# A change to a kernel

A Trainium2 kernel in raw Bass. Each change is traced through the code before it is run; then its result is given, and at the end why.

## The inputs

From the reference program:

~~~python
D_MODEL = 1024
BATCH = 1
SEQ = 256
DEPTH = 1
N_MEM = 256
EPS = 1e-6
S5_WIDTH = D_MODEL // 2
S5_GROUP = 16
S5_GROUPS = S5_WIDTH // S5_GROUP
S5_STATE = 64
DT_MIN = 1e-3
DT_MAX = 1e-1
M_WIDTH = D_MODEL // 2
M_HEADS = 4
M_HEAD_DIM = M_WIDTH // M_HEADS
M_CONV = 4
M_CHUNK = 128
X_HEADS = 4
X_HEAD_DIM = D_MODEL // X_HEADS
D_FF = ((8 * D_MODEL // 3 + 255) // 256) * 256
FFN_CONV = 3
IN_WIDTHS = (S5_WIDTH, M_WIDTH, M_WIDTH, M_WIDTH, M_WIDTH, M_HEADS, M_HEADS, 2 * D_MODEL)
IN_WIDTH = sum(IN_WIDTHS)
DEPTH_2 = 2
Q_BLOCK = 128
LN_EPS = 1e-5
RMS_EPS = 1e-5
N_BUCKETS = 32
MAX_DISTANCE = 2048
N_BIAS_COLS = 16
A_HEADS = 4
A_QK = 64
A_V = 128
B_PAIRS = ((128, 1), (512, 4), (2048, 16))
B_HEADS = 4
B_DIM = 64
C_HEADS = 8
C_KV_GROUPS = 2
C_DIM = 64
CMP_LEN = 32
CMP_STRIDE = 16
CMP_HIDDEN = 256
SLC_BLOCK = 64
SLC_TOP_N = 16
SLC_Q_CHUNK = 32
WIN_SIZE = 512
D_HEADS = 8
D_Q_LORA = 384
D_KV_LORA = 256
D_NOPE = 64
D_ROPE = 32
D_V = 64
ROPE_THETA = 10000.0
CONV_W = 3
def setup_inputs(seed=0):
    out = dict(first_inputs(seed))
    for name, value in second_inputs(seed + 1).items():
        if name != "x":
            out[name + "_2"] = value
    return out
def setup_inputs(seed=0):
    import zlib
    import numpy as np
    out = dict(_drawn_inputs(seed))
    spreads = {}
    factors = {'s5_lam_re': 64.0,
     's5_lam_im': 41.72,
     's5_b_re': 60.504,
     's5_b_im': 59.528,
     's5_c_re': 58.384,
     's5_c_im': 59.496,
     's5_log_dt': 43.184,
     's5_b_glu': 8.0,
     'm_conv_b': 8.0,
     'm_b_i': 8.0,
     'm_norm_g': 4.997,
     'b_gate': 8.0,
     'x_norm_g': 8.0,
     'mem_norm_g': 8.0,
     'f_norm_g': 3.629,
     'f_conv_b': 7.372,
     'ev_lambda_2': 3.395,
     'ev_subln_2': 8.0,
     'od_cmp_pe_2': 8.0,
     'od_q_norm_2': 8.0,
     'od_kv_norm_2': 8.0,
     'ffn_conv_b_2': 8.0}
    for name, (base, spread) in spreads.items():
        noise = np.random.default_rng([zlib.crc32(name.encode()), seed]).standard_normal(out[name].shape)
        drawn = base * np.exp(spread * noise) if base else spread * noise
        out[name] = jnp.asarray(drawn.astype(out[name].dtype))
    for name, factor in factors.items():
        out[name] = (out[name] * factor).astype(out[name].dtype)
    return out
~~~

## The kernel

This version passes the check below. Parts that the changes do not touch are left out, as marked.

~~~python
import math
from contextlib import ExitStack
import concourse.bass as bass
from concourse import mybir
F32 = mybir.dt.float32
F32R = mybir.dt.float32r
BF16 = mybir.dt.bfloat16
I32 = mybir.dt.int32
ACT = mybir.ActivationFunctionType
ALU = mybir.AluOpType
AX = mybir.AxisListType
P = 128
SEQ, D, NT, KD = 256, 1024, 2, 8
# ... lines 14 to 30 left out
VECS = [
    [("mix_norm_g", 8), ("x_norm_g", 8), ("mem_norm_g", 8), ("f_norm_g", 8), ("m_conv_w", 32), ("m_conv_b", 8),
     ("s5_b_glu", 4), ("s5_d", 4), ("m_norm_g", 4), ("b_gate", 16), ("ev_subln_2", 1), ("od_q_norm_2", 3),
# ... lines 34 to 50 left out
    def at(self, n):
        return self.h, n
# ... lines 53 to 62 left out
class Kernel:
    def __init__(self, nc, ins, out):
        self.nc, self.I, self.out = nc, ins, out
        self.T, self.A, self.V, self.G, self.S = nc.tensor, nc.scalar, nc.vector, nc.gpsimd, nc.sync
# ... lines 67 to 97 left out
    def setup_memory(self):
        nc = self.nc
        self.X = self.sb("X", [P, NT, D])[:, :, :]
        self.hT = self.sb("hT", [P, KD, SEQ])[:, :, :]
        self.rowsb = self.sb("rowsb", [P, 2, D])
# ... lines 103 to 108 left out
        self.memT = self.early.enter_context(nc.sbuf_tensor("memT", [P, KD, SEQ], F32))[:, :, :]
# ... lines 110 to 146 left out
    def take(self, *banks):
        for b in banks:
            if self.bank_free[b] is not None:
# ... lines 150 to 155 left out
    def fill(self, b, by, also=()):
        self.fills[b] += 1
        f = (b, self.fills[b], by.last())
        for a in (b, *also):
            self.bank_free[a] = self.drained(f)
# ... lines 161 to 163 left out
    def drained(self, fill):
        return self.s_drained[fill[0]].at(fill[1])
    def drain(self, eng, ins, fill):
        ins.then_inc(self.s_drained[fill[0]].h, 1)
        eng.wait_ge(*self.drained(fill))
# ... lines 169 to 171 left out
    def act_rms(self, src, dst, scratch, ss, second=None):
        A = self.A
        self.a1(A.activation(scratch, src[:, 0, :], ACT.Square, accum_out=ss[:, 0:1]))
        if second is not None:
# ... lines 176 to 178 left out
        if dst is not None:
# ... lines 180 to 188 left out
        V = self.V
# ... lines 190 to 203 left out
    def pe_transposes(self, src, kt=KD, banks=TAIL):
        T, out = self.T, []
        for k0 in range(0, kt, 2):
            b = self.next_bank(banks)
            self.take(b)
            for kk in range(min(2, kt - k0)):
                for t in range(NT):
                    mm = T.transpose(self.ps[:, b, (2 * kk + t) * P:(2 * kk + t + 1) * P],
                                     src[:, t, (k0 + kk) * P:(k0 + kk + 1) * P], self.ident)
            out.append(self.filled(mm, b))
        return out
    def act_drain_gain(self, fills, dst, gain, kt=KD):
        A = self.A
        for i, k0 in enumerate(range(0, kt, 2)):
            if k0 % 4 == 0:
                continue
            A.wait_ge(*self.full(fills[i]))
            n = min(2, kt - k0)
            for kk in range(n):
                src = self.ps[:, fills[i][0], kk * SEQ:(kk + 1) * SEQ]
                ins = A.activation(dst[:, k0 + kk, :], src, ACT.Copy, scale=self.col(gain, k0 + kk))
                if kk == n - 1:
                    self.drain(A, ins, fills[i])
                else:
                    self.a1(ins)
    def dve_drain_gain(self, fills, dst, gain, kt=KD):
        V = self.V
        for i, k0 in enumerate(range(0, kt, 2)):
            if k0 % 4:
                continue
            V.wait_ge(*self.full(fills[i]))
            n = min(2, kt - k0)
            for kk in range(n):
                src = self.ps[:, fills[i][0], kk * SEQ:(kk + 1) * SEQ]
                ins = V.tensor_scalar(dst[:, k0 + kk, :], src, self.col(gain, k0 + kk), None, ALU.mult)
                if kk == n - 1:
                    self.drain(V, ins, fills[i])
                else:
                    self.v1(ins)
    def dve_drain_plain(self, fills, dst, kt=KD):
        V = self.V
        for i, k0 in enumerate(range(0, kt, 2)):
            V.wait_ge(*self.full(fills[i]))
            self.drain(V, V.tensor_copy(dst[:, k0:k0 + 2, :], self.ps[:, fills[i][0], :].rearrange("p (a n) -> p a n", a=2)), fills[i])
    def pe_wait_drained(self, fills):
        for f in fills:
            self.T.wait_ge(*self.drained(f))
    def block1_memory(self):
# ... lines 252 to 254 left out
        self.W1, self.W1scr = p(8192, NT, D), p(10240, D)
# ... lines 256 to 261 left out
        self.uT, self.yS, self.yM = p(15408, 4, SEQ), p(16432, 4, SEQ), p(17456, 4, SEQ)
        self.qkp = p(18480, 8, SEQ + 3)
        self.va, self.o = p(20552, 2, H4, 132), p(21608, 2, 512)
        self.gates, self.memscr = p(22632, 16, SEQ), p(22632, D)
# ... lines 266 to 269 left out
        self.vX = self.hT.rearrange("p k n -> p (k n)").rearrange("p (t d) -> p t d", t=NT)
# ... lines 271 to 275 left out
        self.gif = self.sm(16).rearrange("p (c n) -> p c n", c=2)
    def early_units(self):
        I = self.I
        w_in, wkv = I["w_in"][0], I["x_wkv"][0]
        hT, mT = self.hT, self.memT
        u = [("F", w_in, 512, hT, KD, 256, 256)]
        u += [("T", w_in, 2560, hT, KD, 8, 8)]
        u += [("F", w_in, 512 + c * 256, hT, KD, 256, 256) for c in range(1, 4)]
        u += [("F", w_in, c * 256, hT, KD, 256, 256) for c in range(2)]
        u += [("T", w_in, 1536 + c * 256, hT, KD, 256, 256) for c in range(2)]
# ... lines 286 to 293 stand in the diff
        self.eu = u
        self.eu_fills = [None] * len(u)
    def sync_loads(self):
        S, I = self.S, self.I
        S.dma_start(self.X[:, 0, :], I["x"][0, 0:P]).then_inc(*self.s_x0.inc(16))
        S.dma_start(self.X[:, 1, :], I["x"][0, P:2 * P]).then_inc(*self.s_x1.inc(16))
        S.dma_start(self.cst[:, :], I["cst"]).then_inc(*self.s_cst.inc(16))
        chunk = lambda a: a.rearrange("(m c) -> m c", c=P)
        flat = {
            "m_conv_w": I["m_conv_w"][0].rearrange("j (m c) -> (j m) c", c=P),
# ... lines 304 to 327 left out
    def sync_block1(self):
        S, I = self.S, self.I
        for u in range(1, 7):
            self.sync_ring(u)
        S.dma_start(self.MEM, I["mem"][0].rearrange("(t p) d -> p t d", p=P)).then_inc(*self.s_mem.inc(16))
        for u in range(7, len(self.eu)):
            self.sync_ring(u)
    def ring_view(self, u):
        _, _, _, _, k, per, _ = self.eu[u]
        return shaped(self.ring[:, u % RING, 0:k * per], (k, per))
    def sync_ring(self, u):
        kind, w, c0, _, k, per, n = self.eu[u]
        s = u % RING
        if u >= RING:
# ... lines 342 to 348 stand in the diff
        T.wait_ge(*self.s_ring[u % RING].next("T", 16))
        fills, halves = [], max(1, per // 256)
        apart = u == len(self.eu) - 1
        for hh in range(halves):
            b = self.next_bank()
            self.take(b)
            for j in range(2):
                if apart and j:
                    fills.append(self.filled(mm, b))
                    b = self.next_bank()
# ... lines 359 to 364 stand in the diff
                    else:
                        mm = T.matmul(o, xT[:, kk, j * P:(j + 1) * P], v[:, kk, hh * 256:hh * 256 + n],
                                      start=kk == 0, stop=kk == k - 1)
            fills.append(self.filled(mm, b))
        self.eu_fills[u] = fills
    def unit_bank(self, u, hh=0):
        b = self.eu_fills[u][hh][0]
        n = self.eu[u][6]
        return self.ps[:, b, 0:2 * n].rearrange("p (a n) -> p a n", a=2)
    def pe_block1(self):
        T, ps = self.T, self.ps
        s5 = self.s5sem
# ... lines 377 to 387 left out
        self.h1_fills = self.pe_transposes(self.W1)
        T.wait_ge(*s5["ld"].next("T"))
        self.ld_fill = self.filled(T.transpose(ps[:, 2, 0:S5N], self.LD[0:S5N, :], self.ident[0:S5N, 0:S5N]), 2)
        self.pe_wait_drained(self.h1_fills[-2:])
        self.bu_fills, self.s5y_fills = [], []
        for u in (0, 1, 2):
            self.pe_unit(u)
        self.pe_s5_b()
        self.pe_unit(3)
        self.pe_mlstm_sums()
# ... lines 398 to 439 stand in the diff
            self.pe_unit(u)
# ... lines 441 to 448 stand in the diff
            self.T.matmul(self.ps[:, b, :], self.zb[:, 0:P], self.zb[:, :], start=True, stop=True)
    def pe_s5_b(self):
        T, ps = self.T, self.ps
        T.wait_ge(*self.s_s5in.at(8 * 16))
        self.bt_fills = []
        for i in range(2):
            self.take(i)
            for c4 in range(4):
                mm = T.transpose(ps[:, i, c4 * P:(c4 + 1) * P],
                                 self.Bf[i][:, 4 * c4:4 * c4 + 4, :].rearrange("p n h -> p (n h)"), self.ident)
            self.bt_fills.append(self.filled(mm, i))
    def pe_s5_c(self):
        T, ps = self.T, self.ps
# ... lines 462 to 467 left out
    def pe_s5_in(self, c4):
        self.take(0, 1, 2, 3)
        for i in range(2):
            for m in range(4):
                mm = self.T.matmul(self.ps[:, m, i * 256:i * 256 + 256], self.BT[i][32 * m:32 * m + 32, c4, :],
                                   self.uT[32 * m:32 * m + 32, c4, :], start=True, stop=True, tile_position=(32 * m, 0))
        self.bu_fills.append(self.filled(mm, 3, also=(0, 1, 2)))
    def pe_s5_out(self, c4):
        T = self.T
        T.wait_ge(*self.s5sem["x"].next("T"))
        b = self.next_bank()
        self.take(b)
        for i in range(2):
            for m in range(4):
                mm = T.matmul(self.ps[32 * m:32 * m + 32, b, 0:256], self.Cs[i][:, 4 * c4 + m, :], self.W5[5 + i][:, m, :],
                              start=i == 0, stop=i == 1, tile_position=(0, 32 * m))
        self.s5y_fills.append(self.filled(mm, b))
    def pe_mlstm_sums(self):
        T, ps = self.T, self.ps
# ... lines 487 to 493 left out
        T, ps = self.T, self.ps
# ... lines 495 to 499 left out
    def pe_mlstm_scores(self):
        T, ps, m = self.T, self.ps, self.mls
# ... lines 502 to 504 left out
        self.pe_wait_drained([self.eu_fills[7][0]])
# ... lines 506 to 515 left out
    def pe_mlstm_turn(self):
        T, ps = self.T, self.ps
        self.pe_wait_drained([self.kt_fill, self.eu_fills[8][0]])
# ... lines 519 to 530 left out
        T, ps = self.T, self.ps
# ... lines 532 to 546 left out
    def act_copy_unit(self, u, dst):
        f = self.eu_fills[u][0]
        self.A.wait_ge(*self.full(f))
        self.drain(self.A, self.A.copy(dst, self.unit_bank(u)), f)
    def act_block1(self):
# ... lines 552 to 557 left out
        A.wait_ge(*self.drained(self.vec_fills[1]))
        self.act_drain_gain(self.h1_fills, self.hT, "mix_norm_g")
        self.act_copy_unit(0, self.qkp[:, 0:2, 3:])
        self.act_copy_unit(1, self.gif)
        self.act_mlstm_decay()
        self.act_copy_unit(2, self.qkp[:, 2:4, 3:])
        self.act_silu(0)
        self.act_silu(1)
        self.act_copy_unit(3, self.qkp[:, 4:6, 3:])
        self.act_silu(2)
        self.act_silu(3)
        self.act_copy_unit(4, self.qkp[:, 6:8, 3:])
        self.act_silu(4)
        self.act_silu(5)
        self.act_mlstm_exp()
        self.act_copy_unit(5, self.uT[:, 0:2, :])
        self.act_silu(6)
        self.act_silu(7)
        self.act_copy_unit(6, self.uT[:, 2:4, :])
        self.act_fill_unit(7)
        A.wait_ge(*self.s_mem.at(16))
        self.act_rms(self.MEM, self.MEM, self.memscr, self.ss_mem)
        self.act_fill_unit(8)
        A.wait_ge(*self.full(self.st_fill))
        self.drain(A, A.copy(self.ST.rearrange("p n s -> p (n s)"), ps[:, 0:2, :].rearrange("p c n -> p (c n)")), self.st_fill)
        self.act_drain_gain(self.mem_fills, self.memT, "mem_norm_g")
        self.act_fill_unit(9)
        A.wait_ge(*self.mls["num"].next("A"))
        self.done(A, A.activation(self.den, self.N[:, :, 128], ACT.Abs), self.mls["absden"])
        self.act_fill_unit(10)
# ... lines 588 to 617 stand in the diff
        bank = self.unit_bank(u)
        if u < 9:
            A.wait_ge(*self.full(f))
            dst = self.va[:, :, 2 * (u - 7):2 * (u - 7) + 2, 0:P]
            self.a1(A.copy(dst[:, 0], bank[:, 0].rearrange("p (h d) -> p h d", h=2)))
            self.drain(A, A.copy(dst[:, 1], bank[:, 1].rearrange("p (h d) -> p h d", h=2)), f)
        elif u < 11:
            A.wait_ge(*self.full(f))
            self.drain(A, A.activation(self.o[:, :, (u - 9) * 256:(u - 8) * 256], bank, ACT.Sigmoid), f)
        elif u < 19:
            m = 2 * (u - 11)
            A.wait_ge(*self.full(f))
            self.a1(A.activation(self.gates[:, m, :], bank[:, 0, :], ACT.Sigmoid, bias=self.col("b_gate", m)))
            self.drain(A, A.activation(self.gates[:, m + 1, :], bank[:, 1, :], ACT.Sigmoid, bias=self.col("b_gate", m + 1)), f)
# ... lines 632 to 638 stand in the diff
        self.a1(A.activation(self.lse, self.fx, ACT.Abs))
        self.a1(A.activation(self.lse, self.lse, ACT.Exp, scale=-1.0))
        self.done(A, A.activation(self.lse, self.lse, ACT.Ln, bias=1.0), m["lse"])
    def act_mlstm_exp(self):
        A, m = self.A, self.mls
        A.wait_ge(*m["e"].next("A"))
        self.done(A, A.activation(self.E, self.E, ACT.Exp), m["eexp"])
        A.wait_ge(*m["wst"].next("A"))
        self.a1(A.activation(self.iw, self.iw, ACT.Exp))
        self.a1(A.activation(self.em, self.em, ACT.Exp, scale=-1.0))
# ... lines 649 to 653 left out
    def act_s5_gelu(self, c4):
        A = self.A
        A.wait_ge(*self.drained(self.s5y_fills[c4]))
        self.done(A, A.activation(self.yS[:, c4, :], self.yS[:, c4, :], ACT.Gelu_apprx_tanh), self.s5sem["y"])
    def dve_block1(self):
        V, ps = self.V, self.ps
        s5 = self.s5sem
        self.done(V, V.memset(self.zb[:, :], 0.0), self.s_zb)
        self.dve_rms(self.X, self.W1, self.ss_x, D, RMS_EPS_1)
# ... lines 663 to 670 left out
        self.done(V, V.tensor_copy(self.LD[0:S5N, :].rearrange("n (g p) -> n g p", g=2), bc(self.ld2[0:S5N, :], 2, [S5N, 2, 64])), s5["ld"])
        self.dve_drain_gain(self.h1_fills, self.hT, "mix_norm_g")
# ... lines 673 to 682 left out
        self.dve_conv_qk(3)
        self.dve_gates_rows()
        self.dve_s5_c()
        self.dve_conv_qk(4)
        self.dve_conv_qk(5)
        self.dve_gates_max()
        self.dve_conv_qk(6)
        self.dve_conv_qk(7)
        self.dve_rms(self.MEM, self.MEM, self.ss_mem, D, RMS_EPS_1)
        self.dve_mlstm_scores()
# ... lines 693 to 709 stand in the diff
                V.wait_ge(*self.full(f))
                self.drain(V, V.tensor_tensor(self.M[:, m:m + 2, :], self.unit_bank(u, hh), self.gates[:, m:m + 2, :], ALU.mult), f)
        for u in (30, 31):
            for hh in range(2):
                f, m = self.eu_fills[u][hh], 4 * (u - 30) + 2 * hh
                V.wait_ge(*self.full(f))
                self.drain(V, V.tensor_tensor(self.Mt, self.unit_bank(u, hh), self.gates[:, 8 + m:10 + m, :], ALU.mult), f)
                self.done(V, V.tensor_tensor(self.M[:, m:m + 2, :], self.M[:, m:m + 2, :], self.Mt, ALU.add), s5["merged"])
    def dve_exp(self, x, out, s=None):
        v, v1 = self.V, self.v1
# ... lines 720 to 804 left out
    def dve_s5_scan(self, c4):
        v, v1, s5 = self.V, self.v1, self.s5sem
# ... lines 807 to 811 left out
        if c4 == 0:
            v.wait_ge(*s5["tab"].at(1))
# ... lines 814 to 831 left out
        self.done(v, v.tensor_tensor(xi, xi, t1, ALU.add), s5["x"])
# ... lines 833 to 837 left out
    def dve_gates_sum(self):
        v, m = self.V, self.mls
        v.wait_ge(*self.drained(self.eu_fills[1][0]))
# ... lines 841 to 873 left out
    def dve_conv_qk(self, i):
        v, v1, qk, qkp = self.V, self.v1, self.qk, self.qkp
        v.wait_ge(*self.drained(self.eu_fills[(0, 2, 3, 4)[i // 2]][0]))
# ... lines 877 to 897 left out
    def dve_mlstm_values(self):
# ... lines 899 to 903 left out
        N, T = self.N, self.Tn
# ... lines 905 to 917 left out
        v.wait_ge(*self.drained(self.eu_fills[9][0]))
        v.wait_ge(*self.drained(self.eu_fills[10][0]))
# ... lines 920 to 925 left out
    def pool_block1(self):
        G, I = self.G, self.I
# ... lines 928 to 967 left out
    def block1(self):
        sem = self.sem
        self.s5sem = {n: sem(f"s_s5_{n}") for n in ("ld", "w", "tab", "cn", "x", "y", "glu", "merged")}
# ... lines 971 to 989 left out
    def late_memory(self):
# ... lines 991 to 993 left out
        self.hTr = self.sb("hT_parts", [P, 2, KD, SEQ], F32R)[:, :, :, :]
# ... lines 995 to 997 left out
        for at in (8192, 14336, 16774):
# ... lines 999 to 1004 left out
    def late_units(self):
        I = self.I
        self.lu = lu = []
        def unit(w, c0, k=KD, per=256, split=True):
            lu.append(((k, per), lambda v: [(v, w.rearrange("(k p) n -> p k n", p=P)[:, :, c0:c0 + per])], 1, split))
            return len(lu) - 1
        def ffn(w_up, w_down, first):
            up, down = w_up.rearrange("(k p) n -> p k n", p=P), w_down.rearrange("(k p) n -> p k n", p=P)
            at = {}
            def add(n, i):
                if n == "d":
                    lu.append(((2, D), lambda v: [(v, down[:, 2 * i:2 * i + 2, :])], 1, True))
                else:
                    c0 = 256 * (i + FI * (first if n == "a" else 1 - first))
                    lu.append(((KD, 256), lambda v: [(v, up[:, :, c0:c0 + 256])], 1, True))
# ... lines 1020 to 1035 left out
        at = {c: unit(I["ev_w_in_2"][0], c * 256) for c in self.ev_order}
# ... lines 1037 to 1041 left out
        for kv in range(2):
            lu.append(((KD, 256), lambda v, kv=kv: [
# ... lines 1044 to 1049 left out
        for i in range(4):
            kv, half = divmod(i, 2)
            if i < 2:
                lu.append(((KD, 2, 2, 64), lambda v, u=i: [
# ... lines 1054 to 1056 left out
            else:
                lu.append(((KD, 256), lambda v, c0=768 + 128 * (i - 2): [
# ... lines 1059 to 1067 left out
        self.split_no, self.slot, self.before, self.raw_count = [], {}, {}, []
# ... lines 1069 to 1102 left out
    def act_split(self, u):
# ... lines 1104 to 1108 left out
        if self.before.get(u) is not None:
# ... lines 1110 to 1116 left out
        V, s, (high, low) = self.V, self.split_no[u], self.parts_of(u)
# ... lines 1118 to 1126 left out
    def pe_ready(self, ready, tiles, kk):
        for t in tiles:
            i = 2 * t + kk // 4
            if ready[i] is not None:
                self.T.wait_ge(*ready[i])
                ready[i] = None
    def pe_late(self, u, kind, xT, n=256, banks=TAIL, ready=None, apart=False):
        T = self.T
# ... lines 1135 to 1146 left out
        for hh in range(halves):
            b = self.next_bank(banks)
            self.take(b)
            for j in range(2):
# ... lines 1151 to 1155 left out
                for kk in range(k):
                    if ready is not None:
                        self.pe_ready(ready, range(NT) if kind == "F" else (j,), kk)
                    for q, (w, x) in enumerate(pairs):
                        first, last = kk == 0 and q == 0, kk == k - 1 and q == len(pairs) - 1
                        if kind == "F":
                            mm = T.matmul(o, w[:, kk, hh * 256 + j * P:hh * 256 + (j + 1) * P], x[:, kk, :], start=first, stop=last)
                        else:
                            mm = T.matmul(o, x[:, kk, j * P:(j + 1) * P], w[:, kk, hh * 256:hh * 256 + n], start=first, stop=last)
            fills.append(self.filled(mm, b, by=self.s_unit if hh == halves - 1 else None))
# ... lines 1166 to 1174 left out
    def dve_evac_halves(self, fill, dst):
        bank = self.bank2(fill)
        self.V.wait_ge(*self.full(fill))
        self.v1(self.V.tensor_copy(dst[0:64, 0], bank[0:64]))
        self.drain(self.V, self.V.tensor_copy(dst[64:128, 1], bank[64:128]), fill)
    def pe_tiles(self, src, normed, idle):
        T, out = self.T, []
# ... lines 1182 to 1200 left out
    def act_tile_parts(self, fills, free):
        A = self.A
        if free is not None:
# ... lines 1204 to 1208 left out
        V = self.V
# ... lines 1210 to 1212 left out
    def act_parts(self, fills, free, gain=None):
        A = self.A
        if free is not None:
            A.wait_ge(*free)
        for i, f in enumerate(fills):
            hi = self.hTr[:, 0, 2 * i:2 * i + 2, :]
            A.wait_ge(*self.full(f))
            if gain is None:
                self.done(A, A.copy(hi, self.bank2(f)), self.s_hhi)
            else:
                bank = self.bank2(f)
                self.a1(A.activation(hi[:, 0, :], bank[:, 0, :], ACT.Copy, scale=self.col(gain, 2 * i)))
                self.done(A, A.activation(hi[:, 1, :], bank[:, 1, :], ACT.Copy, scale=self.col(gain, 2 * i + 1)), self.s_hhi)
    def dve_parts(self, fills, gain=None):
        V = self.V
        for i, f in enumerate(fills):
            hi, lo = self.hTr[:, 0, 2 * i:2 * i + 2, :], self.hTr[:, 1, 2 * i:2 * i + 2, :]
            bank = self.bank2(f)
            V.wait_ge(*self.s_hhi.next("V"))
            if gain is None:
                self.drain(V, V.tensor_tensor(lo, bank, hi.bitcast(F32), ALU.subtract), f)
            else:
                self.v1(V.scalar_tensor_tensor(lo[:, 0, :], bank[:, 0, :], self.col(gain, 2 * i), hi[:, 0, :].bitcast(F32),
                                               ALU.mult, ALU.subtract))
                self.drain(V, V.scalar_tensor_tensor(lo[:, 1, :], bank[:, 1, :], self.col(gain, 2 * i + 1),
# ... lines 1238 to 1240 left out
    def norm_cols(self, ln, i, j):
        c = ln * KD + 4 * (i % 2) + j
        return self.col("ln_g_2", c), self.col("ln_b_2", c)
    def act_norm_parts(self, fills, ln, at, free):
        A = self.A
        A.wait_ge(*free)
        for i, f in enumerate(fills):
            x32, bank = self.norm_place(at, i), self.tile_bank(f)
            if i < 3:
                A.wait_ge(*self.full(f))
                for j in range(4):
                    g, b = self.norm_cols(ln, i, j)
                    ins = A.activation(x32[:, j, :], bank[:, j, :], ACT.Identity, bias=b, scale=g)
# ... lines 1254 to 1257 left out
            else:
                A.wait_ge(*self.drained(f))
            self.done(A, A.copy(self.tile_part(0, i), x32), self.s_hhi)
    def dve_norm_parts(self, fills, ln, at):
        V = self.V
        for i in (0, 1, 3, 2):
            if i == 3:
                f = fills[3]
                x32, bank = self.norm_place(at, i), self.tile_bank(f)
                V.wait_ge(*self.full(f))
                for j in range(4):
                    g, b = self.norm_cols(ln, i, j)
                    ins = V.tensor_scalar(x32[:, j, :], bank[:, j, :], g, b, ALU.mult, ALU.add)
# ... lines 1271 to 1278 left out
        V = self.V
# ... lines 1280 to 1297 left out
        V, mv = self.V, self.mv
# ... lines 1299 to 1301 left out
        V, mv = self.V, self.mv
# ... lines 1303 to 1307 left out
        V, X, mv = self.V, self.X, self.mv
        self.done(V, V.tensor_scalar(X[:, 1, :], X[:, 1, :], mv[:, 1, 0:1], mv[:, 1, 1:2], ALU.subtract, ALU.mult), self.s_xv)
    def pool_rows(self, i, src, n=D):
# ... lines 1311 to 1326 left out
    def pe_ffn(self, ready):
        T = self.T
# ... lines 1329 to 1331 left out
        self.pe_up("a", 0, ready)
# ... lines 1333 to 1340 left out
    def pe_up(self, n, i, ready=None):
        T, u = self.T, self.ff[n, i]
# ... lines 1343 to 1346 left out
        for m in range(2):
            for kk in range(KD):
                if ready is not None:
                    self.pe_ready(ready, range(NT), kk)
                for q, (w, x) in enumerate(((wh, xh), (wh, xl), (wl, xh))):
                    mm = T.matmul(self.ps[:, b, m * 256:m * 256 + 256], w[:, kk, m * P:(m + 1) * P], x[:, kk, :],
                                  start=kk == 0 and q == 0, stop=kk == KD - 1 and q == 2)
        self.ff_fills[n, i] = self.filled(mm, b, by=self.s_unit)
    def pe_down(self, i):
        T = self.T
# ... lines 1357 to 1367 left out
        T, i = self.T, FI - 1
# ... lines 1369 to 1399 left out
    def act_conv(self, n, i, cols):
# ... lines 1401 to 1404 left out
        bank = self.bank2(f)
        for m in range(2):
            ins = A.activation(y[:, m, :], bank[:, m, :], ACT.Identity, bias=cols("b", n, 2 * i + m), scale=cols(2, n, 2 * i + m))
# ... lines 1408 to 1417 left out
    def act_gelu(self, i):
        y = self.y[i % 2][0]
        self.A.wait_ge(*self.drained(self.ff_fills["a", i]))
        self.done(self.A, self.A.activation(y, y, ACT.Gelu_apprx_tanh), self.s_gelu)
    def act_high(self, i):
        if self.ff_kind == 1:
            self.A.wait_ge(*self.s_prod.next("A"))
        else:
            self.A.wait_ge(*self.drained(self.ff_fills["b", i]))
        self.done(self.A, self.A.copy(self.gTr[:, i % 2, 0], self.g32[i % 2]), self.s_ghi)
    def dve_affine(self, i):
        V, (t, c) = self.V, divmod(i, 4)
# ... lines 1430 to 1452 left out
    def dve_conv(self, n, i, cols):
        V, f, y = self.V, self.ff_fills[n, i], self.y[i % 2][n == "b"]
        bank = self.bank2(f)
        V.wait_ge(*self.s_tap.next("V"))
        for m in range(2):
            for d, tap in ((1, 1), (2, 0)):
                ins = V.scalar_tensor_tensor(y[:, m, d:SEQ], bank[:, m, 0:SEQ - d], cols(tap, n, 2 * i + m), y[:, m, d:SEQ],
# ... lines 1460 to 1468 left out
        V, p = self.V, i % 2
# ... lines 1470 to 1501 left out
    def pe_scores(self, i):
# ... lines 1503 to 1505 left out
        for c0, w, lhsTs, rhss in g["qk"]:
            for kk, (l, r) in enumerate(zip(lhsTs, rhss)):
                mm = self.T.matmul(S[:, c0:c0 + w], l, r, start=kk == 0, stop=kk == len(lhsTs) - 1)
        g["s"] = self.filled(mm, 2 * p + 1, also=(2 * p,))
    def pe_turn(self, i):
        g, bl = self.att[i], self.att[i]["blocks"]
        self.T.wait_ge(*self.drained(g["s"]))
        g["t"] = []
        for b0 in range(0, len(bl), 4):
            bank = 4 + b0 // 4
            self.take(bank)
            for j, (c0, w) in enumerate(bl[b0:b0 + 4]):
                mm = self.T.transpose(self.ps[0:w, bank, j * P:(j + 1) * P], self.sc[i % 2][:, c0:c0 + w], self.ident)
            g["t"].append(self.filled(mm, bank))
    def pe_values(self, i):
# ... lines 1521 to 1524 left out
        for c0, n, terms in g["pv"]:
            for kk, (b, r) in enumerate(terms):
                mm = self.T.matmul(self.ps[:, 6 + p, c0:c0 + n], self.pt[p][0:kw, b * P:(b + 1) * P], r,
                                   start=kk == 0, stop=kk == len(terms) - 1)
# ... lines 1529 to 1549 left out
    def act_exp(self, i):
        A, g, p, b = self.A, self.att[i], i % 2, i % 4
        if i >= 4:
            A.wait_ge(*self.drained(self.att[i - 4]["o"]))
# ... lines 1554 to 1559 left out
        src, scale = (self.scores(i), g["scale"]) if g["bias"] is None else (self.sc[p], 1.0)
# ... lines 1561 to 1588 left out
    def dve_max(self, i):
        V, g, p = self.V, self.att[i], i % 2
# ... lines 1591 to 1594 left out
        if g["bias"] is not None:
# ... lines 1596 to 1604 left out
        if g["bias"] is None:
# ... lines 1606 to 1612 left out
    def dve_sum(self, i):
        V, g = self.V, self.att[i]
        V.wait_ge(*self.drained(g["s"]))
        self.v1(V.tensor_reduce(self.dn[i % 4][:, 0:len(g["segs"])], self.by_segment(g, self.sc[i % 2]), AX.X, ALU.add))
    def dve_out(self, i):
        V, g, p = self.V, self.att[i], i % 2
        d = self.dn[i % 4][:, 0:len(g["segs"])]
        V.wait_ge(*self.drained(g["s"]))
# ... lines 1621 to 1627 left out
    def causal(self, t, heads, q, k, bt, scale, vrhs, dv, out):
# ... lines 1629 to 1635 left out
        return self.group(scale, bias,
# ... lines 1637 to 1639 left out
                          [(j * dv, dv, [(j * nk + kt, vrhs(h, kt)) for kt in range(nk)]) for j, h in enumerate(heads)], out)
# ... lines 1641 to 1667 left out
    def sync_bias_rows(self):
        for c, (c0, w) in enumerate(self.CLS):
            self.S.wait_ge(*self.drained(self.brow_fills[c]))
            self.S.dma_start(self.I["scratch"][c0:c0 + w, :], self.brow[0:w, c, :]).then_inc(*self.s_brow.inc(16))
    def pool_bias_rows(self):
        scr = self.I["scratch"]
        self.G.wait_ge(*self.s_brow.at(64))
        for h in range(NCLS):
            hh, c = divmod(h - 9, 3)
            row = h if h < 9 else 9 + 4 * c + hh
# ... lines 1678 to 1690 left out
        V, c0 = self.V, 512 * self.dve_flips
# ... lines 1692 to 1700 left out
    def dve_add_tile(self, t, f, alpha=None):
        V, xs = self.V, self.X[:, t, 768:1024]
        V.wait_ge(*self.full(f))
        if alpha is None:
# ... lines 1705 to 1708 left out
    def dve_add_half(self, b, alpha=None):
        V, (t, h), f = self.V, divmod(b, 2), self.y_fills[b]
        xs = self.X[:, t, h * 512:(h + 1) * 512]
        V.wait_ge(*self.full(f))
        if alpha is None:
# ... lines 1714 to 1717 left out
    def act_square(self, t, c, w, f, scr, parts):
        A, xs = self.A, self.X[:, t, c * w:(c + 1) * w]
        A.wait_ge(*self.drained(f))
# ... lines 1721 to 1729 left out
    def dve_sumsq(self, t, parts, ss, eps):
        V = self.V
        V.wait_ge(*self.s_ss.next("V"))
        self.v1(V.tensor_reduce(ss[:, t:t + 1], parts[:, t, :], AX.X, ALU.add))
        self.dve_var(ss[:, t:t + 1], D, eps)
    def dve_rms_tile(self, t, dst, ss, row, s):
        V = self.V
# ... lines 1737 to 1739 left out
    def dve_add_chunk(self, c, f, alpha=None):
        V, xs = self.V, self.X[:, :, c * 256:(c + 1) * 256]
        V.wait_ge(*self.full(f))
        if alpha is None:
# ... lines 1744 to 1747 left out
    def cross_attention(self):
        W, scr = self.place(4096, NT, D), self.place(6144, D)
        qT, y = self.place(4096, 8, SEQ), self.place(6144, NT, D)
        ss1, ss2, ss_f = self.sm(NT), self.sm(NT), self.sm(NT)
        sq = self.sm(NT * 4).rearrange("p (t c) -> p t c", t=NT)
        xrow, frow = self.place(14408, D), self.place(16384, D)
        x_fills = [self.eu_fills[u][0] for u in (32, 33, 34)]
# ... lines 1755 to 1757 left out
        T = self.T
        hf = self.pe_tiles(W, [self.s_xn.next("T") for _ in range(NT)], (3, 0, 8, 3, 6))
        self.pe_bias_rows()
        ready = [self.drained(f) for f in hf]
        qf = [self.pe_late(u, "F", self.hparts, ready=ready)[0] for u in self.u_wq]
# ... lines 1763 to 1770 left out
        ff = self.pe_tiles(W, [self.s_xn.next("T") for _ in range(NT)], (3, 0, 8, 3, 6))
        self.new_ffn(0, 0)
        self.pe_ffn([self.drained(f) for f in ff])
        S = self.S
        S.wait_ge(*self.full(self.eu_fills[32][-1]))
# ... lines 1776 to 1783 left out
        A.wait_ge(*self.full(self.eu_fills[34][0]))
        self.act_split(first)
        self.act_squares(x_fills, self.eu_fills[35], scr, sq, ss1)
# ... lines 1787 to 1808 left out
        V = self.V
# ... lines 1810 to 1814 left out
        for t in range(NT):
            self.dve_add_tile(t, self.eu_fills[35][t])
# ... lines 1817 to 1854 left out
    def cross_group(self, t, hp, qT, y):
# ... lines 1856 to 1859 left out
        return self.group(
# ... lines 1861 to 1864 left out
            [(j * 256, 256, [(2 * j + kt, self.vX[:, kt, (h0 + j) * 256:(h0 + j + 1) * 256]) for kt in range(2)]) for j in range(2)], out)
    def even_layer(self):
# ... lines 1867 to 1874 left out
        for t in range(NT):
            for mp in range(2):
                groups.append(self.causal(
                    t, [mp * 4 + h for h in range(4)], lambda m: [qa[:, m, :]], lambda m: [ka[:, m // 2, :]],
                    (0, 4, self.BTl[:, 0:4, :]), 0.125, lambda m, kt: va[:, kt, (m % 4) * P:(m % 4 + 1) * P], P,
# ... lines 1880 to 1888 left out
        T = self.T
        hf = self.pe_tiles(self.X, [self.s_final.at(t + 1) for t in range(NT)], (7, 12, 5, 1, 3))
        ready = [self.drained(f) for f in hf]
        pf = {c: self.pe_late(self.u_ev[c], "T" if c in (4, 5, 8, 11, 14) else "F", self.hparts, ready=ready)[0] for c in self.ev_order}
# ... lines 1893 to 1895 left out
        yf = self.pe_transposes(y, kt=6, banks=(4, 5))
# ... lines 1897 to 1915 left out
        V = self.V
# ... lines 1917 to 1971 left out
    def dilated_group(self, t, hh, B, y):
        keys, nk, n = (t + 1) * P, t + 1, len(hh)
        def bias(S, sc):
            f = lambda a: a[:, 0:3 * n * keys].rearrange("p (h k) -> p h k", h=3 * n)
            return [(f(sc), f(S), self.BTl[:, 9 + 3 * hh[0]:9 + 3 * hh[0] + 3 * n, 128 * (1 - t):256])]
        def out(ps, ri, f):
            o = y[:, t, 512 + 64 * hh[0]:512 + 64 * (hh[0] + n)].rearrange("p (h d) -> p h d", h=n)
            self.drain(self.V, self.V.tensor_tensor(o, ps[:, 0:64 * n].rearrange("p (h d) -> p h d", h=n), bc(ri, 2, [P, n, 64]), ALU.mult), f)
        return self.group(
            0.125, bias,
            [((3 * j + i) * keys, keys, [B[i][0][:, h, t * P:(t + 1) * P]], [B[i][1][:, h // 2, 0:keys]])
             for j, h in enumerate(hh) for i in range(3)],
            [(3 * keys * j, 3 * keys) for j in range(n)], [(b * P, P) for b in range(3 * nk * n)],
            [(64 * j, 64, [((3 * j + i) * nk + kt, B[i][2][:, kt, h * 64:h * 64 + 64]) for i in range(3) for kt in range(nk)])
             for j, h in enumerate(hh)], out)
    def layer_tail(self, l, before, of_last):
        at = 3072
        rows = (self.I["ln_g_2"], self.I["ln_b_2"])
        V = self.V
# ... lines 1991 to 1998 left out
        hf = self.pe_tiles(self.X, (self.s_xa.next("T"), self.s_xv.next("T")), (3, 2, 6, 3, 10))
# ... lines 2000 to 2024 left out
    def odd_layer(self):
        at = [4096]
# ... lines 2027 to 2048 left out
        T = self.T
        hf = self.pe_tiles(self.X, (self.s_xa.next("T"), self.s_xv.next("T")), (7, 12, 4, 1, 3))
        ready = self.norm_ready(4)
        gf = [self.pe_late(u, "T", self.hparts, n=n, ready=ready)[0] for u, n in zip(self.u_od, (256, 256, 184))]
        kvf = [self.pe_late(u, "F", self.hparts)[0] for u in self.u_kv]
        self.pe_wait_normed()
        cqf = self.pe_transposes(cqn, kt=3)
        self.pe_wait_normed()
        ckf = self.pe_transposes(ckn, kt=2)
# ... lines 2058 to 2102 left out
        self.act_drain_gain(cqf, cqT, "od_q_norm_2", kt=3)
# ... lines 2104 to 2106 left out
        for hh in range(2):
            self.act_evac(uvf[hh], vm[:, :, hh * 256:(hh + 1) * 256])
# ... lines 2109 to 2122 left out
        V = self.V
# ... lines 2124 to 2132 left out
        self.dve_drain_gain(cqf, cqT, "od_q_norm_2", kt=3)
        self.dve_drain_gain(ckf, ckT, "od_kv_norm_2", kt=2)
        self.dve_split(self.u_uq[0] + 1)
        for hh in range(2):
            self.dve_evac(uqf[hh], uq[:, :, hh * 256:(hh + 1) * 256])
# ... lines 2138 to 2140 left out
        for hh in range(2):
            f = ukf[hh]
            V.wait_ge(*self.full(f))
            part = lambda tt: kf[:, tt, 4 * hh:4 * hh + 4, 0:64]
# ... lines 2145 to 2184 left out
        T, b0, u = self.T, 2 * kv, self.u_cmp[2 * kv + half]
# ... lines 2186 to 2202 left out
    def dve_blocks(self, kv, f, KS, XS):
        V, bank = self.V, self.bank2(f)
        V.wait_ge(*self.full(f))
        self.v1(V.tensor_copy(KS[0:64, 2 * kv:2 * kv + 2, :], bank[0:64]))
        self.drain(V, V.tensor_copy(KS[64:128, 2 * kv:2 * kv + 2, 0:SEQ - 1], bank[64:128, :, 1:SEQ]), f)
# ... lines 2208 to 2214 left out
        V, v1, rt, kr, Gt = self.V, self.v1, self.rt, self.kr, self.Gt
# ... lines 2216 to 2236 left out
    def odd_groups(self, qT, kT, vv, kc, vc, qfT, kfT, vm, y):
# ... lines 2238 to 2241 left out
        for br in (1, 2):
            for t in range(NT):
                nh = 8 if t == 0 else 4
                for h0 in range(0, 8, nh):
                    groups.append(self.causal(
                        t, list(range(h0, h0 + nh)), lambda h: [qh(h)], lambda h, br=br: [kT[:, br - 1, :]],
                        (0, nh, self.BTl[:, h0:h0 + nh, :]), 0.125,
                        lambda h, kt, br=br: vv[:, kt, br - 1, 64 * (h // 4):64 * (h // 4) + 64], 64, self.nsa_out(t, br, h0, nh, y)))
        for t in range(NT):
            nh = 8 if t == 0 else 4
            for h0 in range(0, 8, nh):
                groups.append(self.causal(
                    t, list(range(h0, h0 + nh)), lambda h: [qfT[:, h, :]], lambda h: [kfT[:, h, :]],
                    (0, nh, self.BTl[:, 8:9, :]), 96 ** -0.5, lambda h, kt: vm[:, kt, 64 * h:64 * h + 64], 64,
# ... lines 2256 to 2288 left out
    def last_norm(self):
        V, A, X, mv = self.V, self.A, self.X, self.mv
        for t in range(NT):
            self.act_root(mv[:, t, 1:2])
        for b in range(4):
# ... lines 2294 to 2296 left out
            if b == 2:
                for r in range(2):
                    V.wait_ge(*self.s_rows[r].last())
                self.dve_last(0, slice(0, D), True)
        self.dve_ln_var(1)
        self.dve_last(1, slice(0, D // 2), True)
        self.dve_last(1, slice(D // 2, D), False)
    def dve_last(self, t, c, root):
        V, xs, mv = self.V, self.X[:, t, c], self.mv
# ... lines 2306 to 2310 left out
    def store(self):
        S, X = self.S, self.X
        for i, (t, c) in enumerate(((0, slice(0, D)), (1, slice(0, D // 2)), (1, slice(D // 2, D)))):
# ... lines 2314 to 2326 left out
_INS = ['x', 'mem', 'mix_norm_g', 'w_in', 's5_lam_re', 's5_lam_im', 's5_b_re', 's5_b_im', 's5_c_re', 's5_c_im',
        's5_d', 's5_log_dt', 's5_w_glu', 's5_b_glu', 'm_conv_w', 'm_conv_b', 'm_b_i', 'm_b_f', 'm_norm_g',
# ... lines 2329 to 2356 left out
def kernel(**inputs):
# ... lines 2358 to 2369 left out
    out = nc.dram_tensor("out", (1, SEQ, D), F32, kind="ExternalOutput").ap()
# ... lines 2371 to 2373 left out
~~~

## The check

Each version is built for the chip and then run in the instruction-level simulator with its race detector on. The run must end, and the outputs must be finite and agree with the reference within bounds. A version can fail by a data race, a semaphore race, a deadlock, NaN or inf, wrong values, a read of memory that it has not written, or a refusal by the build. The simulator fills memory that was never written with NaN and refuses most reads of bytes that still belong to an earlier tile.

## Change 1, to the kernel above

~~~diff
--- before.py
+++ after.py
@@ -286,8 +286,10 @@
         u += [("T", w_in, 2048 + c * 256, hT, KD, 256, 256) for c in range(2)]
         u += [("F", w_in, 2568 + c * 256, hT, KD, 256, 256) for c in range(8)]
         u += [("F", wkv, c * 256, mT, KD, 256, 256) for c in range(4)]
-        u += [("T", wkv, D + c * 256, mT, KD, 256, 256) for c in range(4)]
+        values = [("T", wkv, D + c * 256, mT, KD, 256, 256) for c in range(4)]
+        u += values[0:3]
         u += [("F", I["s5_w_glu"][0], 0, self.yS, 4, 512, 256)]
+        u += values[3:4]
         u += [("F", I["w_br_s5"][0], c * 512, self.yG, 4, 512, 256) for c in range(2)]
         u += [("F", I["w_br_m"][0], c * 512, self.yM, 4, 512, 256) for c in range(2)]
         u += [("T", I["w_out"][0], c * 256, self.M, KD, 256, 256) for c in range(4)]
@@ -342,7 +344,7 @@
             self.S.wait_ge(*self.full(self.eu_fills[u - RING][-1]))
         src = w.rearrange("(k p) n -> p k n", p=P)[:, :, c0:c0 + per]
         self.S.dma_start(self.ring_view(u), src).then_inc(*self.s_ring[s].inc(16))
-    def pe_unit(self, u):
+    def pe_unit(self, u, ready=None):
         T = self.T
         kind, _, _, xT, k, per, n = self.eu[u]
         v = self.ring_view(u)
@@ -359,6 +361,8 @@
                     self.take(b)
                 o = self.ps[:, b, 0:n] if apart else self.ps[:, b, j * n:(j + 1) * n]
                 for kk in range(k):
+                    if ready is not None and j == 0 and kk % 2 == 0:
+                        T.wait_ge(*ready[kk // 2])
                     if kind == "F":
                         mm = T.matmul(o, v[:, kk, hh * 256 + j * P:hh * 256 + (j + 1) * P], xT[:, kk, :],
                                       start=kk == 0, stop=kk == k - 1)
@@ -398,42 +402,42 @@
         self.pe_s5_c()
         self.pe_unit(4)
         self.pe_mlstm_rows()
-        for u in (5, 6, 7):
+        for u in (5, 6, 7, 8):
             self.pe_unit(u)
         self.pe_mlstm_scores()
-        self.pe_unit(8)
+        self.pe_unit(9)
         self.pe_mlstm_turn()
         self.pe_wait_normed()
         self.mem_fills = self.pe_transposes(self.MEM)
-        self.pe_unit(9)
+        self.pe_unit(10)
         self.pe_mlstm_values()
-        self.pe_unit(10)
         self.pe_wait_drained([self.eu_fills[5][0], self.eu_fills[6][0], self.bt_fills[1]])
         self.pe_s5_in(0)
-        self.pe_unit(11)
-        self.pe_unit(12)
+        for u in (11, 12, 13):
+            self.pe_unit(u)
         self.pe_s5_in(1)
-        self.pe_unit(13)
         T.wait_ge(*self.mls["h"].next("T"))
         self.ym_fills = self.pe_transposes(self.h8.rearrange("p (c h) d -> p c (h d)", c=2), kt=4)
         self.pe_unit(14)
+        self.pe_unit(15)
         self.pe_s5_out(0)
-        self.pe_unit(15)
+        self.pe_unit(16)
         self.pe_s5_in(2)
-        self.pe_unit(16)
-        self.pe_s5_out(1)
         self.pe_unit(17)
         self.pe_unit(18)
-        self.pe_s5_in(3)
+        self.pe_s5_out(1)
         self.pe_wait_drained(self.mem_fills[-2:])
         self.pe_unit(19)
+        self.pe_s5_in(3)
+        self.pe_unit(20)
+        self.pe_unit(21)
         self.pe_s5_out(2)
-        for u in (20, 21, 22):
+        for u in (22, 23, 24):
             self.pe_unit(u)
         self.pe_s5_out(3)
-        for u in range(23, 27):
-            self.pe_unit(u)
+        self.pe_unit(25)
         T.wait_ge(*s5["y"].at(4))
+        self.pe_unit(26)
         self.pe_unit(27)
         T.wait_ge(*s5["glu"].at(2))
         for u in (28, 29):
@@ -441,8 +445,8 @@
         self.pe_wait_drained(self.ym_fills)
         for u in (30, 31):
             self.pe_unit(u)
-        T.wait_ge(*s5["merged"].at(4))
-        for u in range(32, 36):
+        self.pe_unit(32, [s5["merged"].at(i + 1) for i in range(4)])
+        for u in range(33, 36):
             self.pe_unit(u)
     def pe_zeros(self, b, n):
         for _ in range(n):
@@ -588,30 +592,30 @@
         self.act_root(self.ss_m)
         for u in (11, 12, 13):
             self.act_fill_unit(u)
+        self.act_drain_gain(self.ym_fills, self.yM, "m_norm_g", kt=4)
         self.act_fill_unit(14)
-        self.act_drain_gain(self.ym_fills, self.yM, "m_norm_g", kt=4)
         self.act_fill_unit(15)
+        self.act_fill_unit(16)
         self.act_s5_gelu(0)
-        self.act_fill_unit(16)
-        self.act_fill_unit(17)
-        self.act_fill_unit(18)
+        for u in (17, 18, 19):
+            self.act_fill_unit(u)
         self.act_s5_gelu(1)
-        for u in (19, 20, 21):
+        for u in (20, 21, 22):
             self.act_fill_unit(u)
         self.act_s5_gelu(2)
-        for u in (22, 23, 24):
+        for u in (23, 24):
             self.act_fill_unit(u)
         self.act_s5_gelu(3)
-        for u in (25, 26):
-            self.act_fill_unit(u)
+        self.act_fill_unit(25)
         sg = self.sg
         for hh in range(2):
-            f = self.eu_fills[27][hh]
+            f = self.eu_fills[26][hh]
             A.wait_ge(*self.full(f))
-            bank = self.unit_bank(27, hh)
+            bank = self.unit_bank(26, hh)
             m = 2 * hh
             self.a1(A.activation(sg[:, m, :], bank[:, 0, :], ACT.Sigmoid, bias=self.col("s5_b_glu", m)))
             self.drain(A, A.activation(sg[:, m + 1, :], bank[:, 1, :], ACT.Sigmoid, bias=self.col("s5_b_glu", m + 1)), f)
+        self.act_fill_unit(27)
     def act_fill_unit(self, u):
         A = self.A
         f = self.eu_fills[u][0]
@@ -632,7 +636,8 @@
         elif u < 23:
             self.act_copy_unit(u, self.kX[:, 2 * (u - 19):2 * (u - 19) + 2, :])
         else:
-            self.act_copy_unit(u, self.vX[:, :, (u - 23) * 256:(u - 22) * 256])
+            c = (23, 24, 25, 27).index(u)
+            self.act_copy_unit(u, self.vX[:, :, c * 256:(c + 1) * 256])
     def act_mlstm_decay(self):
         A, m = self.A, self.mls
         A.wait_ge(*m["g"].next("A"))
@@ -693,17 +698,17 @@
         self.dve_drain_gain(self.mem_fills, self.memT, "mem_norm_g")
         self.dve_mlstm_values()
         self.dve_s5_scan(0)
+        self.dve_drain_gain(self.ym_fills, self.yM, "m_norm_g", kt=4)
         self.dve_s5_scan(1)
-        self.dve_drain_gain(self.ym_fills, self.yM, "m_norm_g", kt=4)
         self.dve_s5_scan(2)
         self.dve_s5_scan(3)
         self.dve_s5_y(3)
         sg = self.sg
         for hh in range(2):
             c = slice(2 * hh, 2 * hh + 2)
-            V.wait_ge(*self.drained(self.eu_fills[27][hh]))
+            V.wait_ge(*self.drained(self.eu_fills[26][hh]))
             self.done(V, V.tensor_tensor(self.yG[:, c, :], self.yS[:, c, :], sg[:, c, :], ALU.mult), s5["glu"])
-        V.wait_ge(*self.drained(self.eu_fills[26][0]))
+        V.wait_ge(*self.drained(self.eu_fills[18][0]))
         for u in (28, 29):
             for hh in range(2):
                 f, m = self.eu_fills[u][hh], 4 * (u - 28) + 2 * hh
~~~

### Trace

**Step 1. The hunks.**
- `early_units`: the glu unit moves from index 27 to 26, and the fourth value unit from 26 to 27. The ring slots `u % RING` follow.
- `pe_unit`: a `ready` argument, with waits at even `kk` while `j == 0`.
- `pe_block1`: units 8, 9 and 10 and many later units move relative to `pe_mlstm_scores`, `pe_mlstm_turn`, the `MEM` transposes, `pe_mlstm_values`, `pe_s5_in` and `pe_s5_out`. Unit 32 gets four staged `merged` waits.
- `act_block1`: the ym drain moves before unit 14, the gelus shift, the sigmoids read unit 26, and unit 27 is copied last.
- `act_fill_unit`: the `vX` column index comes from `(23, 24, 25, 27).index(u)`.
- `dve_block1`: the ym drain moves before scan 1, the glu waits use 26, and the gates wait uses 18.

**Step 2. Renumbering.** Units 0–10 are the mixer projections, 11–18 the gates, 19–22 the keys, 23–25 values, 26 glu, 27 the last value, 28–31 the branches and 32–35 the output. Both exchanged units occupy 2048 elements per ring slot (`8*256` and `4*512`), so the view fits. Glu has `per = 512`, so two fills, and Act reads `eu_fills[26][hh]` for `hh` 0 and 1. Unit 27 has one fill and goes to `vX` columns 768–1023; 23, 24 and 25 give c = 0, 1, 2. Every column is written, under the right unit.

**Step 3. Staged waits in unit 32.** Are the chunks of `M` final when read? DVE raises `merged` for m = 0, 2, 4, 6 in that order, each after `M[:, m:m+2]` has its final add. PE waits `at(1)` before kk = 0, `at(2)` before kk = 2, `at(3)` before kk = 4 and `at(4)` before kk = 6, all in `j == 0`. The j = 1 pass follows all four. One engine raises the count in its queue order, so the levels are unambiguous. The later waits sit inside an accumulation group, but the fills that DVE waits for there, of units 28 to 31, are issued earlier on PE. This closes.

**Step 4. The gates wait.** DVE reads `gates[:, 0:16]`. Unit 18 writes m = 14 and 15. Act drains 11 to 18 in order, and `drain` makes Act itself wait on each drained count, so drained 18 covers every gate chunk. The old wait also covered unit 26, whose output is `vX`; DVE does not read `vX` in these products. Each DVE product still waits `full` of unit 28 or later, behind unit 27's matmuls on PE. Nothing opens here.

**Step 5. Late PE, Act and DVE order.** PE does `pe_s5_out(3)`, unit 25, the wait for y = 4, unit 26, unit 27. Act does units 23 and 24, gelu 3, unit 25, the sigmoids on 26, unit 27. Gelu 3 needs DVE's y(3), which needs s5_out(3), already issued. Then `glu` reaches 2 from the two sigmoid drains before PE starts 28. No cycle appears.

The ym part: PE runs 13, the ym transposes, 14; Act runs 13, the ym drain, 14. DVE drains its ym half after scan 0. PE reaches the ym transposes after `pe_s5_in(1)`, which needs only scan 0's drain of banks 0–3, so this agrees too. The line that raises `mls["h"]` is left out.

**Step 6. Unit 9 before the MEM transposes.** The new PE order is
`self.pe_unit(9)`, `self.pe_mlstm_turn()`, `self.pe_wait_normed()`, `self.mem_fills = self.pe_transposes(self.MEM)`, `self.pe_unit(10)`.
In the old order unit 8 stood where 9 stands, and `pe_mlstm_turn` waits for `self.eu_fills[8][0]` to be drained. So no unit fill was outstanding when the transposes began. Now unit 9 can be.

Who drains unit 9? The unchanged Act lines are
`self.act_drain_gain(self.mem_fills, self.memT, "mem_norm_g")` and then `self.act_fill_unit(9)`.
Act is a strict FIFO by the Trainium skill's TensorE page, so unit 9's bank stays occupied until Act has drained its share of `mem_fills`.

**Step 7. The banks by hand.** `pe_transposes(self.MEM)` has kt = 8, so k0 = 0, 2, 4, 6: four fills, each with `b = self.next_bank(banks)` and `self.take(b)`, where `banks=TAIL`. Act drains fills 1 and 3 (`k0 % 4` nonzero); DVE drains 0 and 2.

How many banks does `TAIL` hold? Its definition and `next_bank` are left out. The printed lines point to banks 4–7: `pe_s5_in` owns 0–3 by number; `ld_fill` goes straight into bank 2 with no `take` while h1 fills may still stand; later attention puts scores in 0–3, turns in 4–5 and values in 6–7. The Trainium skill's PSUM page gives eight banks, so four remain.

Take unit 9 in bank 5, with any rotation since. Four successive picks from four banks cover bank 5 once. With no pick in the turn they are 6, 7, 4, 5. Fills 0, 1 and 2 go out. For fill 3, `take(5)` makes PE wait for unit 9's drain. Act drains fill 1, then waits `full(mem_fills[3])`. PE waits for Act's drain of unit 9, and Act waits for PE's fill 3.

**Step 8. Is there an escape?** Another landing place changes less than it seems. If rotation gives bank 5 to fill 0, PE stops before any transpose and Act stops at fill 1. If to fill 1, it is the same. If to fill 2, Act drains fill 1 but still needs fill 3, behind fill 2 on PE. DVE cannot help, since only Act's `act_fill_unit(9)` drains unit 9. Could Act have drained 9 earlier? No: its list is unit 8, the `ST` copy, mem, unit 9. A `TAIL` of five or more banks, or units drawing from a different set, would break the cycle.

**Step 9. Remaining places.** Unit 8 before the scores is harmless by itself: Act fills 7, then 8, and scores wait only on 7 among the unit fills. Unit 10 after the transposes would need just one bank. `pe_s5_in(3)` after unit 19 takes banks drained by scan 2, which needs `pe_s5_in(2)`, issued before 17. Nothing else stops.

**Step 10. Weighing.** The one fault found is the PE–Act cycle around unit 9's bank: five fills outstanding over what the printed lines indicate are four banks, on every schedule. No race or wrong value precedes it. The uncertainty is the unseen size of `TAIL`. The forecast is that the version should deadlock at the MEM transposes.

Verdict before the run: it deadlocks (chance of passing: 23 in 100).

### Result

The version deadlocked.

~~~text
DeadlockException: Deadlock detected!
simulate(): machine quiescent with 16 timeline(s) still parked — deadlock:
  Core 0: PE waits for ACT, ACT waits for PE.
  Core 0: PE is stuck at I-402 (Matmult, kernel.py:211): s_drained7 (Sem118) is 3 and must be >= 4. ACT I-1198 (Activation, kernel.py:224) would add 1, but comes 1 instruction after I-1196, where ACT is stuck; 57 more instructions would add to it.
  Core 0: ACT is stuck at I-1196 (Activation, kernel.py:224): s_filled7 (Sem110) is 4 and must be >= 5. PE I-405 (Matmult, kernel.py:211) would add 1, but comes 3 instructions after I-402, where PE is stuck; 32 more instructions would add to it.
  Core 0: SP is stuck at I-1039 (DMACopy, kernel.py:346): s_filled4 (Sem107) is 4
~~~

## Trying a fix

Steps 6 to 8 found it. `s_drained7` at 3 lacks unit 9's drain. I-402 and I-1196 are the PE and Act sides; I-1198 is merely Act's next increment. The SP entry is cut. Act must drain unit 9 before `mem_fills`; PE's new order can stay.

~~~diff
--- before.py
+++ after.py
@@ -585,6 +585,6 @@
         A.wait_ge(*self.full(self.st_fill))
         self.drain(A, A.copy(self.ST.rearrange("p n s -> p (n s)"), ps[:, 0:2, :].rearrange("p c n -> p (c n)")), self.st_fill)
+        self.act_fill_unit(9)
         self.act_drain_gain(self.mem_fills, self.memT, "mem_norm_g")
-        self.act_fill_unit(9)
         A.wait_ge(*self.mls["num"].next("A"))
         self.done(A, A.activation(self.den, self.N[:, :, 128], ACT.Abs), self.mls["absden"])
~~~

PE issues unit 9 before the transposes, so Act can drain bank 7 without any fill of `mem_fills`, and PE's `take` then passes. Act now writes `o` earlier; the printed places keep it clear of `va` and `memscr`, but the place of `MEM` is left out. Unit 10 also stays in its bank through `pe_mlstm_values`, whose banks are unseen and could hide a second deadlock. Both risks look smaller than the cure. Chance of passing: 83 in 100.

The patched version passed the check.

The pass confirms that draining unit 9 ahead of `mem_fills` removes the cycle, and that unit 10 held through `pe_mlstm_values` causes no deadlock, and no race on `o` was reported; the patched version was not run on a chip. The message does not name unit 9 and `next_bank` is left out, but the pass, with only unit 9's drain moved, ties bank 7 to it. The patch cures the fault and keeps PE's new order. Act's share of the memory drain now follows unit 9's sigmoid.

## Why change 1 failed

Rule: where PE calls `take`, it waits until the bank's previous fill is drained, and Act works in program order. The lines of `take` that wait are left out, but the message shows that wait. In the kernel before the change unit 9 followed the transposes, and `pe_mlstm_turn` waited for unit 8's drain before them.

A chip would hang too: these waits are in the program, and the Trainium skill's hang page lists unsatisfiable semaphore waits as a cause.

The trace in hindsight. The forecast was right, and steps 6 to 8 decided it. Step 7 rested on left-out `TAIL` and `next_bank`, and bank 5 there was only an assumed example; the message shows the blocked bank is 7. Act's wait for that bank's next fill fits an odd fill, 1 or 3, since `act_drain_gain` skips the others. The result settles step 8's doubt: no larger set of banks broke the cycle. Step 9's "scores wait only on 7" and its scan claim, and step 5's on `pe_s5_in(1)`, rested partly on left-out lines; the pass of the patched version shows that no deadlock arises there in the simulator, not what those lines wait for. Step 10's five fills outstanding is false: PE stops before it can issue the fifth, and fills issued earlier can be drained meanwhile. The cycle needs only the one bank that unit 9 holds.

To carry over. When a fill is moved ahead of other fills, one of which can be given its bank, check that the engine that drains it does not first wait for the fill that takes the bank, or for a later one.
